# A change to a kernel

A Trainium2 kernel in raw Bass. Each change is traced through the code before it is run; then its result is given, and at the end why.

## The inputs

From the reference program:

~~~python
D_MODEL = 1024
BATCH = 1
SEQ = 1024
DEPTH = 1
DEC_BATCH = 8
DEC_SEQ = 16
PAST_LEN = 256
CHUNK = 64
HEAD_DIM = 64
ATTN_SCALE = HEAD_DIM ** -0.5
NEG_INF = -1e30
EPS = 1e-6
A_HEADS = 8
A_WIDTH = A_HEADS * HEAD_DIM
A_BACK_CHUNKS = 8
A_PAST = A_BACK_CHUNKS * CHUNK
A_BAND = (A_BACK_CHUNKS + 1) * CHUNK
REL_CLIP = 256
REL_SIZE = (CHUNK - 1) + REL_CLIP + 1
B_HEADS = 8
B_KV_HEADS = 2
B_GROUP = B_HEADS // B_KV_HEADS
B_WIDTH = B_HEADS * HEAD_DIM
B_KV_WIDTH = B_KV_HEADS * HEAD_DIM
B_WINDOW = 128
B_BACK_CHUNKS = B_WINDOW // CHUNK
B_PAST = B_BACK_CHUNKS * CHUNK
B_BAND = (B_BACK_CHUNKS + 1) * CHUNK
MIX_WIDTH = A_WIDTH + B_WIDTH
IN_WIDTH = 3 * A_WIDTH + B_WIDTH + 2 * B_KV_WIDTH
PEER_HEADS = 8
N_KEYS = 128
N_EXPERTS = N_KEYS * N_KEYS
PEER_TOPK = 16
D_KEY = 256
D_HALF = D_KEY // 2
PEER_BLOCK = 128
kernel_name = "hymba_chunk_band_swa_peer_stream_step"
_drawn_inputs = setup_inputs
def setup_inputs(seed: int = 0) -> dict:
    key = jax.random.key(seed)
    ks = jax.random.split(key, 20)
    f32 = jnp.float32
    la = min(A_PAST, PAST_LEN)
    lb = min(B_WINDOW, PAST_LEN)
    def nrm(k, shape, scale):
        return jax.random.normal(k, shape, f32) * scale
    return {
        "x_prompt": nrm(ks[0], (BATCH, SEQ, D_MODEL), 1.0),
        "x_sample": nrm(ks[1], (DEC_BATCH, DEC_SEQ, D_MODEL), 1.0),
        "cache_a_k": nrm(ks[2], (DEPTH, DEC_BATCH, la, A_HEADS, HEAD_DIM), 1.0),
        "cache_a_v": nrm(ks[3], (DEPTH, DEC_BATCH, la, A_HEADS, HEAD_DIM), 1.0),
        "cache_b_k": nrm(ks[4], (DEPTH, DEC_BATCH, lb, B_KV_HEADS, HEAD_DIM), 1.0),
        "cache_b_v": nrm(ks[5], (DEPTH, DEC_BATCH, lb, B_KV_HEADS, HEAD_DIM), 1.0),
        "norm1_g": 1.0 + nrm(ks[6], (DEPTH, D_MODEL), 0.02),
        "w_in": nrm(ks[7], (DEPTH, D_MODEL, IN_WIDTH), D_MODEL ** -0.5),
        "rel_bias": nrm(ks[8], (DEPTH, A_HEADS, REL_SIZE), 0.1),
        "sinks": nrm(ks[9], (DEPTH, B_HEADS), 0.5),
        "out_norm_a_g": 1.0 + nrm(ks[10], (DEPTH, A_WIDTH), 0.02),
        "out_norm_b_g": 1.0 + nrm(ks[11], (DEPTH, B_WIDTH), 0.02),
        "w_out": nrm(ks[12], (DEPTH, MIX_WIDTH, D_MODEL), MIX_WIDTH ** -0.5),
        "norm2_g": 1.0 + nrm(ks[13], (DEPTH, D_MODEL), 0.02),
        "w_query": nrm(ks[14], (DEPTH, D_MODEL, PEER_HEADS * D_KEY), D_MODEL ** -0.5),
        "sub_keys": nrm(ks[15], (DEPTH, PEER_HEADS, 2, N_KEYS, D_HALF), D_HALF ** -0.5),
        "expert_u": nrm(ks[16], (DEPTH, N_EXPERTS, D_MODEL), D_MODEL ** -0.5),
        "expert_v": nrm(ks[17], (DEPTH, N_EXPERTS, D_MODEL), PEER_HEADS ** -0.5),
        "norm_f_g": 1.0 + nrm(ks[18], (D_MODEL,), 0.02),
    }
def setup_inputs(seed=0):
    import zlib
    import numpy as np
    out = dict(_drawn_inputs(seed))
    spreads = {}
    factors = {'out_norm_a_g': 9.629, 'out_norm_b_g': 9.61, 'norm2_g': 8.95, 'norm_f_g': 8.414}
    for name, (base, spread) in spreads.items():
        noise = np.random.default_rng([zlib.crc32(name.encode()), seed]).standard_normal(out[name].shape)
        drawn = base * np.exp(spread * noise) if base else spread * noise
        out[name] = __import__('jax').numpy.asarray(drawn.astype(out[name].dtype))
    for name, factor in factors.items():
        out[name] = (out[name] * factor).astype(out[name].dtype)
    return out
~~~

## The kernel

This version passes the check below. Parts that the changes do not touch are left out, as marked.

~~~python
import concourse.bass as bass
from concourse import mybir
from concourse.alu_op_type import AluOpType as ALU
from contextlib import ExitStack
F32 = mybir.dt.float32
U32 = mybir.dt.uint32
BF16 = mybir.dt.bfloat16
ACT = mybir.ActivationFunctionType
AX_X = mybir.AxisListType.X
P = 128
D = 1024
KD = D // P
HD = 64
H = 8
AW = H * HD
NT_PROMPT = 8
NT = 9
W_IN = 3 * AW + AW + 4 * HD
A_BLK = 5
A_KEYS = A_BLK * P
B_KEYS = 2 * P
STREAMS = 8
FR = 16
# ... lines 24 to 30 left out
TOPK = 16
ROWS = [TOPK // (i + 1) for i in range(TOPK)]
CAND = sum(ROWS)
SLOTS = H * TOPK
# ... lines 35 to 37 left out
FOURS = SLOTS // 4
# ... lines 39 to 47 left out
        pe.setdefault(at, []).append(("q", i // 4, i % 4))
        if i % 4 == 3:
            pe.setdefault(at + 1, []).append(("keys", i // 4))
            act.setdefault(at + 1, []).append(("q", i // 4))
            act.setdefault(at + 2, []).append(("keys", i // 4))
    length, spent = sum(STEP_LENGTH[s[0]] for s in SELECTION), 0
    for s in SELECTION:
        dve.setdefault(select_at + spent * select_fours // length, []).append(s)
        spent += STEP_LENGTH[s[0]]
    last = select_at + select_fours
    dve[last - 1].append(("shift",))
    act.setdefault(last, []).append(("gates",))
    dve[last] = [("gates",)]
    pe.setdefault(last + 1, []).extend([("turn_experts",), ("turn_gates",)])
    act.setdefault(last + 2, []).append(("turned",))
    dve[last + 2] = [("turned",)]
    return pe, act, dve
# ... lines 65 to 77 stand in the diff
slot, spent = 0, 0
for s in SELECTION:
    while slot < 7 and spent >= FIRST_SHARE[slot]:
        slot, spent = slot + 1, 0
    FIRST_AT[slot][spent >= FIRST_LEAD[slot]].append(s)
    spent += STEP_LENGTH[s[0]]
ARENA = 56000
V_RING, VB_RING = 6, 3
Z_IN = 3 * AW + P
BLOCKS = (0, 1, 3, 4, 2)
PIECES = range(5)
FILL = ((2, 4), (2, 4), (4, 2), (2, 4), (2, 2), (2, 2), (2, 2), (2, 2))
FILL_SAMPLE = ((2, 6), (2, 6), (2, 6), (2, 6), (2, 6), (0, 0), (0, 0), (0, 0))
def fill(t, m, behind):
    counts = FILL if t + 1 < NT_PROMPT else FILL_SAMPLE
    first = sum(sum(c) for c in counts[:m]) + (counts[m][0] if behind else 0)
    return [(i // KD, i % KD) for i in range(first, first + counts[m][behind])]
def ends(t, m, behind):
    return [k for k, j in fill(t, m, behind) if j == KD - 1]
OUT_ORDER = ((1, 0, 2), (1, 1, 3), (0, 0, 6), (0, 1, 7))
OUT_ORDER_SAMPLE = ((1, 0, 0), (1, 1, 1), (0, 0, 6), (0, 1, 7))
S_A, S_B = slice(0, CA + FR), slice(CA + 2 * FR, CA + 3 * FR + CB)
S_KEYS = S_B.stop
class Chain:
    def __init__(self, eng, sem):
        self.eng, self.sem, self.n = eng, sem, 0
# ... lines 104 to 107 left out
    def mark(self, ins):
        ins.then_inc(self.sem, 1)
        self.n += 1
# ... lines 111 to 116 left out
def invert_rms(dve, ch, r, squares, tmp, width):
    v, q = tmp[:, 0, :], tmp[:, 1, :]
    ch.mark(dve.tensor_scalar(v, squares, 1.0 / width, EPS, ALU.mult, ALU.add))
    ch.mark(dve.reciprocal(r, r))
    ch.settle()
    ch.mark(dve.tensor_tensor(q, r, r, ALU.mult))
    ch.settle()
    ch.mark(dve.tensor_tensor(q, q, v, ALU.mult))
    ch.settle()
    ch.mark(dve.tensor_scalar(q, q, -0.5, 1.5, ALU.mult, ALU.add))
    ch.settle()
    ch.mark(dve.tensor_tensor(r, r, q, ALU.mult))
    ch.settle()
def build(nc, ins, outs):
# ... lines 131 to 133 left out
    h_dram = nc.dram_tensor("h_scratch", (NT * P, D), F32, kind="Internal").ap()
    ctx = ExitStack()
    with ctx:
        def sem(name):
            return ctx.enter_context(nc.semaphore(name))
        PS = ctx.enter_context(nc.psum_tensor("PS", [P, 8, 512], F32))
# ... lines 140 to 142 left out
        arena_t = ctx.enter_context(nc.sbuf_tensor("arena", [P, ARENA], F32))
# ... lines 144 to 146 left out
        top = [0]
        def carve(*shape):
            n = 1
            for s in shape:
                n *= s
            v = arena_t[:, top[0]:top[0] + n]
            top[0] += n
            assert top[0] <= ARENA, top[0]
            if len(shape) == 2:
                v = v.rearrange("p (a b) -> p a b", a=shape[0])
            return v
# ... lines 158 to 160 left out
        shared_top = top[0]
        RING_AT = shared_top
        w_out_sb = carve(KD, D)
        overlay = top[0]
        bias_a_sb = carve(H, A_KEYS)
        bias_b_sb = carve(H, B_KEYS)
        end_overlay = top[0]
        top[0] = overlay
        ckT_sb = [carve(4, CA) for _ in range(2)]
        cv_sb = [carve(2, AW) for _ in range(2)]
        ckbT_sb = [carve(CB) for _ in range(2)]
        cvb_sb = [carve(P) for _ in range(2)]
        vnew_sb = [carve(AW) for _ in range(2)]
        bias_s_sb = carve(2, S_KEYS)
        assert top[0] <= end_overlay, (top[0], end_overlay)
        top[0] = end_overlay
        k_all = carve(4, NT_PROMPT * P)
        kb_all = carve(NT_PROMPT * P)
        STATE_AT = top[0]
        top[0] = end_overlay
        sc_s = [carve(S_KEYS) for _ in range(4)]
        sq_s = carve(KD, P)
        assert top[0] <= STATE_AT
        top[0] = STATE_AT
        x_2 = carve(D)
# ... lines 186 to 203 left out
        EARLY_AT = top[0]
        v_0, vb_0, vb_1 = carve(AW), carve(P), carve(P)
        top[0] += 3
        ROWS_AT = top[0]
        x_sb = [carve(D), carve(D), x_2]
        z = carve(Z_IN)
        xT = carve(KD, P)
        sc = [carve(A_KEYS) for _ in range(4)]
        xn = carve(KD, P)
        v_ring = [v_0] + [carve(AW) for _ in range(V_RING - 1)]
        vb_ring = [vb_0, vb_1, carve(P)]
        xn_flat = xn.rearrange("p a b -> p (a b)")
        PT, OA, OB, OB_SAMPLE, SSQ, UNIT = 4, 6, 2, 7, 5, 7
# ... lines 217 to 219 left out
        w_in_in = [[sem(f"w_in_in{c}_{half}") for half in range(2)] for c in range(5)]
# ... lines 221 to 223 left out
        pool_chain = sem("pool_chain")
# ... lines 225 to 262 left out
        dnm_ready = sem("dnm_ready")
        dsd_ready = sem("dsd_ready")
# ... lines 265 to 268 left out
        dpT_psum = sem("dpT_psum")
        dpT_ready = sem("dpT_ready")
        do_psum = sem("do_psum")
        def a_blocks(t):
            return min(t + 1, A_BLK)
        def b_blocks(t):
            return min(t + 1, 2)
        def has_own(t, m):
            return m < 4 and a_blocks(t) == A_BLK
        def owns(pair):
            return sum(has_own(q // 8, q % 8) for q in range(pair + 1))
        def width(t, m):
            return P * (a_blocks(t) if m < 4 else b_blocks(t))
        def out_place(t, i):
            return (OUT_ORDER if t < NT_PROMPT else OUT_ORDER_SAMPLE)[i]
        def flat(bank):
# ... lines 285 to 319 stand in the diff
        c_left = s_left[:, 0:CAND]
        fv = carve(H, TOPK)
        fi_u = carve(H, TOPK).bitcast(U32)
        fi = carve(H, TOPK)
        eidx = carve(SLOTS)
        gate = carve(SLOTS)
# ... lines 326 to 337 stand in the diff
        h_in = [sem(f"h_in{p}") for p in range(3)]
        rank_ready = sem("rank_ready")
        zeros_ready = sem("zeros_ready")
        pick_ready = sem("pick_ready")
        ss2_ready = sem("ss2_ready")
# ... lines 343 to 349 stand in the diff
        q_ready = sem("q_ready")
        key_psum = sem("key_psum")
        key_ready = sem("key_ready")
        halves_done = sem("halves_done")
        g_shift = sem("g_shift")
        g_exp = sem("g_exp")
        eidx_ready = sem("eidx_ready")
        gate_ready = sem("gate_ready")
        turn_psum = sem("turn_psum")
        gate_T_ready = sem("gate_T_ready")
        routed = sem("routed")
        uv_in = [sem(f"uv_in{s}") for s in range(RING)]
        xb_ready = sem("xb_ready")
        dots_ready = sem("dots_ready")
        gelu_ready = sem("gelu_ready")
        wgt_ready = sem("wgt_ready")
# ... lines 366 to 374 left out
        with nc.Block() as block:
            @block.sync
            def _(sp):
# ... lines 378 to 384 left out
                for c in BLOCKS:
                    cols = slice(512 * c, min(512 * c + 512, W_IN))
                    for half in range(2):
                        ks = slice(4 * half, 4 * half + 4)
# ... lines 389 to 395 left out
                sp.dma_start(sink_sb[:, 0:H], sinks[0:1, :].broadcast_to([P, H])).then_inc(const_in, 16)
# ... lines 397 to 400 left out
                def store_kv(t):
                    sp.wait_ge(z_ready, 5 * t + 5)
                    sample = t == NT_PROMPT
                    rows = slice(0, P) if sample else slice((t - 4) * P, (t - 3) * P)
                    sp.dma_start((ak_s if sample else ak_p)[rows, :], z[:, AW:2 * AW]).then_inc(kv_stored, 16)
                    sp.dma_start((av_s if sample else av_p)[rows, :], v_ring[t % V_RING]).then_inc(kv_stored, 16)
                    if t >= NT_PROMPT - 1:
                        sp.dma_start(bk_s if sample else bk_p, z[:, 3 * AW:Z_IN]).then_inc(kv_stored, 16)
                        sp.dma_start(bv_s if sample else bv_p, vb_ring[t % VB_RING]).then_inc(kv_stored, 16)
                def store_h(t):
                    sp.wait_ge(h_ready, 4 * t + 4)
                    sp.dma_start(h_dram[t * P:(t + 1) * P, :], x_sb[t % 3]).then_inc(h_stored, 16)
                    sp.wait_ge(h_stored, 16 * t + 16)
                def load_keys(b):
                    q = cache_k_in[b % 2]
                    sp.dma_start(ckT_sb[b % 2].rearrange("p a b -> p (a b)"), ckT[b * P:(b + 1) * P, :]).then_inc(q, 16)
                    sp.dma_start(ckbT_sb[b % 2], ckbT[b * P:(b + 1) * P, :]).then_inc(q, 16)
                def load_cached_values(b):
                    q = cache_v_in[b % 2]
                    sp.dma_start(cv_sb[b % 2], cv[b * CA:(b + 1) * CA, :].rearrange("(a p) c -> p a c", p=P)).then_inc(q, 16)
                    sp.dma_start(cvb_sb[b % 2], cvb[b * P:(b + 1) * P, :]).then_inc(q, 16)
                def load_new_values(b):
# ... lines 423 to 436 stand in the diff
                for t in range(NT_PROMPT):
                    if t >= 4:
                        store_kv(t)
                    if t >= 1:
                        store_h(t - 1)
                        if t + 2 < NT:
                            rows = x_prompt[(t + 2) * P:(t + 3) * P, :] if t + 2 < NT_PROMPT else x_sample
                            sp.dma_start(x_sb[(t + 2) % 3], rows).then_inc(x_in[(t + 2) % 3], 16)
                    if t + 2 < NT:
                        load_turned(t + 2)
                sp.dma_start(hb[0], h_dram[0:P, :]).then_inc(h_in[0], 16)
                def load_query_weights(k):
                    cols = slice(512 * k, 512 * k + 512)
                    sp.dma_start(w_query_sb[:, :, cols], w_query.rearrange("(k p) n -> p k n", p=P)[:, :, cols])\
                      .then_inc(w_query_in[k], 16)
                store_kv(NT_PROMPT)
                sp.wait_ge(proj_psum, 5 * NT)
                sp.dma_start(g2_bc, g2[0:1, :].broadcast_to([P, D])).then_inc(g2_in, 16)
                load_query_weights(0)
                sp.dma_start(subk_sb.rearrange("p a b -> p (a b)"), subk).then_inc(subk_in, 16)
                sp.wait_ge(s_read, 16 * NT_PROMPT)
                sp.dma_start(bias_s_sb, bias_s).then_inc(bias_s_in, 16)
                load_keys(0)
                load_cached_values(0)
                load_query_weights(1)
                sp.wait_ge(kv_stored, 16 * 14)
                load_new_values(0)
                load_keys(1)
                load_cached_values(1)
                load_new_values(1)
# ... lines 467 to 473 stand in the diff
                        load_keys(b)
                    if b >= 4:
                        sp.wait_ge(do_psum, b - 3)
                        load_cached_values(b - 2)
                        load_new_values(b - 2)
                store_h(NT_PROMPT)
# ... lines 480 to 486 stand in the diff
                        if t + 2 < NT:
# ... lines 488 to 495 stand in the diff
            def _(pool):
                ch = Chain(pool, pool_chain)
                ch.mark(pool.memset(ident, 0.0))
                ch.settle()
                pool.memset(eps, EPS).then_inc(ident_ready, 1)
                pool.wait_ge(ident_ready, 1)
                pool.affine_select(out=ident, in_=ident, compare_op=ALU.not_equal, fill=1.0, base=0,
                                   pattern=[[-1, P]], channel_multiplier=1).then_inc(ident_ready, 1)
                pool.wait_ge(ident_ready, 2)
                def gain(t):
                    if t == 0:
                        pool.wait_ge(g1_in, 16)
                    pool.wait_ge(xT_loaded, 16 * (t + 1))
                    pool.tensor_tensor(xT, xT, g1_sb.unsqueeze(2).broadcast_to([P, KD, P]), ALU.mult).then_inc(xT_ready, 1)
                gain(0)
                pool.memset(ones, 1.0).then_inc(masks, 1)
                pool.wait_ge(masks, 1)
                pool.memset(qT[:, KD * P:KD * P + FR], 0.0).then_inc(masks, 1)
                pool.wait_ge(masks, 2)
                pool.wait_ge(const_in, 16 * 5)
                pool.memset(bias_a_sb[0:64, :, A_KEYS - 64:A_KEYS], NEG).then_inc(masks, 1)
                pool.wait_ge(masks, 3)
                pool.memset(bias_a_sb[64:P, :, 0:64], NEG).then_inc(masks, 1)
                pool.wait_ge(masks, 4)
                for t in range(1, NT):
                    gain(t)
                pool.wait_ge(kv_stored, 16 * 14)
                pool.wait_ge(wo_psum, 4 * NT_PROMPT)
                pool.iota(rank, pattern=[[1, CAND]], base=0, channel_multiplier=0,
                          allow_small_or_imprecise_dtypes=True).then_inc(rank_ready, 1)
                pool.wait_ge(rank_ready, 1)
                ch.mark(pool.memset(pick, 0.0))
                ch.settle()
# ... lines 529 to 541 stand in the diff
                        n = t * SLOTS + o
                        tok = 32 * (o % 4) + o // 4
                        r = n % RING
                        if n == 0:
                            pool.wait_ge(do_psum, STREAMS)
                            pool.wait_ge(ssq_psum, NT)
                        if n == RING - FIRST_BLOCK:
                            pool.wait_ge(wo_psum, 4 * NT)
                        if n >= RING and (n - RING) % 4 == 0:
                            pool.wait_ge(four_used, (n - RING) // 4 + 1)
                        pool.indirect_dma_start(
                            out=uv[r], out_offset=None, in_=experts,
                            in_offset=bass.IndirectOffsetOnAxis(ap=expert_T[t % 2][:, tok:tok + 1], axis=0))\
                            .then_inc(uv_in[r], 16)
            @block.scalar
            def _(act):
                def norm(t):
# ... lines 559 to 563 left out
                    act.activation(rstd[:, 0:1], ss[:, 0:1], ACT.Sqrt, bias=eps, scale=1.0 / D).then_inc(rms_ready, 1)
# ... lines 565 to 605 left out
                def output(t, g, bank):
# ... lines 607 to 612 left out
                    half = slice(4 * g, 4 * g + 4)
# ... lines 614 to 644 left out
                            act.activation(w, w, ACT.Copy, scale=rcp[:, c:c + 1]).then_inc(dp_ready, 1)
                def route(t, step, k=0):
                    p = t % 2
                    queries_in, keys_in = (Q_FIRST, K_FIRST) if t == 0 else (Q_BANK, K_BANK)
                    if step == "norm":
                        act.wait_ge(h_in[t % 3], 16 * (t // 3) + 16)
                        act.activation(x2 if t else x2T_flat, hb[t % 3], ACT.Square, accum_out=ss2[:, 0:1]).then_inc(ss2_ready, 1)
                        act.wait_ge(ss2_ready, t + 1)
                        act.activation(rstd2[:, 0:1], ss2[:, 0:1], ACT.Sqrt, bias=eps, scale=1.0 / D)\
                           .then_inc(rms2_ready, 1)
                    if step == "x2T":
                        act.wait_ge(x2T_psum, t + 1)
                        act.copy(x2T_flat, flat(PT if t == 0 else Q_BANK)).then_inc(x2T_ready, 1)
                    if step == "q":
                        act.wait_ge(q_psum, 4 * t + k + 1)
                        act.copy(qT2.rearrange("p a b -> p (a b)"), PS[:, queries_in, :]).then_inc(q_ready, 1)
                    if step == "keys":
# ... lines 662 to 669 stand in the diff
                        act.copy(s_sb[:, at:at + 4, :].rearrange("p a b -> p (a b)"), PS[:, keys_in, :])\
                           .then_inc(key_ready, 1)
                    if step == "gates":
                        act.wait_ge(g_shift, t + 1)
                        act.activation(gate, gate, ACT.Exp).then_inc(g_exp, 1)
                    if step == "turned":
                        act.wait_ge(turn_psum, 2 * t + 2)
                        act.copy(gate_T[p], PS[:, keys_in, 0:P]).then_inc(gate_T_ready, 1)
                        act.wait_ge(gate_T_ready, t + 1)
                def squares(t):
                    act.wait_ge(acc_free, t + 1)
                    act.wait_ge(split_ready, 3 * min(t + 3, NT))
                    act.wait_ge(x2T_psum, min(t + 3, NT))
                    act.activation(x2, hb[t % 3], ACT.Square, accum_out=ss2[:, 1:2]).then_inc(ssf_ready, 1)
                    act.wait_ge(ssf_ready, t + 1)
                    act.activation(rstd2[:, 1:2], ss2[:, 1:2], ACT.Sqrt, bias=eps, scale=1.0 / D)\
                       .then_inc(rmsf_ready, 1)
                act.wait_ge(ident_ready, 2)
                norm(0)
# ... lines 689 to 691 left out
                norm(1)
                for t in range(NT_PROMPT):
# ... lines 694 to 708 left out
                    if t + 1 == NT_PROMPT:
                        route(0, "norm")
                    out_rms(t)
                    if t + 2 < NT:
                        norm(t + 2)
# ... lines 714 to 733 left out
                for t in range(NT):
                    for f in range(FOURS):
                        if t + 1 < NT:
                            for step, *k in ACT_AT[t == 0].get(f, ()):
                                route(t + 1, step, *k)
                        if t + 2 < NT:
# ... lines 740 to 749 left out
                        for g in range(4):
                            tok = 32 * g + f
                            act.activation(wz[n % 2][:, g, 31:32], a_gelu[n % 2][:, g:g + 1], ACT.Copy,
                                           scale=gate_T[t % 2][:, tok:tok + 1]).then_inc(wgt_ready, 1)
                squares(NT - 1)
            @block.vector
            def _(dve):
                ch = Chain(dve, dve_chain)
                def norm(t):
# ... lines 759 to 761 left out
                    invert_rms(dve, ch, rstd[:, 0:1], ss[:, 0:1], newton[:, :, 0:1], D)
                    dve.sem_inc(rstd_ready, 1)
                def keys(t):
                    slot = slice(t * P, (t + 1) * P)
# ... lines 766 to 775 left out
                def residual(t, i):
                    group, half, bank = out_place(t, i)
                    cols = slice(512 * half, 512 * half + 512)
# ... lines 779 to 806 left out
                def normalise(t, m):
                    w, pair = width(t, m), slice(2 * m, 2 * m + 2)
                    dve.wait_ge(e_ready, 2 * (8 * t + m) + 2)
                    if m >= 4:
                        dve.wait_ge(es_ready, 4 * t + m - 3)
                        ch.mark(dve.tensor_tensor(den[:, pair], den[:, pair], es[:, 2 * m - 8:2 * m - 6], ALU.add))
                        ch.settle()
                    ch.mark(dve.reciprocal(rcp[:, pair], den[:, pair]))
# ... lines 815 to 834 left out
                def stream_reciprocals(b):
# ... lines 836 to 838 left out
                    ch.mark(dve.tensor_tensor(den[:, 4 * q + 2:4 * q + 4], den[:, 4 * q + 2:4 * q + 4], es[:, 2 * q:2 * q + 2],
# ... lines 840 to 842 left out
                def dot(t, o):
                    n = t * SLOTS + o
                    r = n % RING
                    dve.wait_ge(xb_ready, n + 1)
# ... lines 847 to 849 left out
                    dve.tensor_tensor_reduce(uv[r][:, 0:D], uv[r][:, 0:D], xb(n), 1.0, 0.0, ALU.mult, ALU.add,
                                             a_dot[(n // 4) % 2][:, n % 4:n % 4 + 1]).then_inc(dots_ready, 1)
                def top16(values, left, src, idx):
                    ch.mark(dve.max(values[:, 0:8], src))
                    ch.settle()
                    ch.mark(dve.match_replace(left, values[:, 0:8], src, LOWEST))
                    ch.mark(dve.max_index(idx[:, 0:8], values[:, 0:8], src))
                    ch.settle()
                    ch.mark(dve.max(values[:, 8:16], left))
                    ch.settle()
                    ch.mark(dve.max_index(idx[:, 8:16], values[:, 8:16], left))
                def route(t, step, k=0, h=0):
                    p = t % 2
                    hs = slice(QSP * k, QSP * (k + 1))
                    if step == "norm":
                        if t == 0:
                            dve.wait_ge(g2_in, 16)
                            dve.wait_ge(qkT_psum, 4 * NT)
                            dve.wait_ge(kv_stored, 16 * 14)
                        dve.wait_ge(rms2_ready, t + 1)
# ... lines 870 to 886 stand in the diff
                            dve.wait_ge(key_ready, 4 * t + k + 1)
                            ch.pass_on()
                        top16(sv[:, l, :], s_left, s_sb[:, 4 * (k % 2) + h, :], si_u[:, l, :])
                        ch.settle()
# ... lines 891 to 898 stand in the diff
                        sv4 = sv.rearrange("p (h two) k -> p h two k", two=2)
                        ch.mark(dve.tensor_scalar(si4[:, hs, 0, :], si4[:, hs, 0, :], float(NKEYS), None, ALU.mult))
                        ch.settle()
                        at = 0
                        for i, w in enumerate(ROWS):
                            if w == 1 and i and ROWS[i - 1] == 1:
                                continue
                            m = ROWS.count(1) if w == 1 else 1
                            for dst, v4 in ((cand, sv4), (expert_of, si4)):
                                if w == 1:
                                    a = v4[:, hs, 0, i:i + m]
                                    b = v4[:, hs, 1, 0:1].broadcast_to([P, QSP, m])
                                else:
                                    a = v4[:, hs, 0, i:i + 1].broadcast_to([P, QSP, w])
                                    b = v4[:, hs, 1, 0:w]
                                ch.mark(dve.tensor_tensor(dst[:, hs, at:at + w * m], a, b, ALU.add))
                            at += w * m
                        assert at == CAND
# ... lines 917 to 921 left out
                    if step == "experts":
                        l = QSP * k + h
                        ch.mark(dve.tensor_copy(fi[:, l, :], fi_u[:, l, :]))
                        ch.settle()
                        ch.mark(dve.tensor_tensor(onehot, rank.unsqueeze(1).broadcast_to([P, TOPK, CAND]),
                                                  fi[:, l, :].unsqueeze(2).broadcast_to([P, TOPK, CAND]), ALU.is_equal))
                        ch.settle()
                        ch.mark(dve.tensor_tensor(onehot, onehot,
                                                  expert_of[:, l, :].unsqueeze(1).broadcast_to([P, TOPK, CAND]), ALU.mult))
# ... lines 931 to 934 left out
                    if step == "shift":
                        dve.tensor_tensor(gate.rearrange("p (h k) -> p h k", h=H), fv,
                                          fv[:, :, 0:1].broadcast_to([P, H, TOPK]), ALU.subtract).then_inc(g_shift, 1)
                    if step == "gates":
                        g3 = gate.rearrange("p (h k) -> p h k", h=H)
                        dve.wait_ge(g_exp, t + 1)
                        ch.mark(dve.tensor_reduce(gden, g3, AX_X, ALU.add))
                        ch.settle()
                        ch.mark(dve.reciprocal(gden, gden))
                        ch.settle()
                        dve.tensor_tensor(g3, g3, gden.unsqueeze(2).broadcast_to([P, H, TOPK]), ALU.mult)\
# ... lines 946 to 954 left out
                def finish(t):
# ... lines 956 to 958 left out
                    invert_rms(dve, ch, rstd2[:, 1:2], ss2[:, 1:2], newton2, D)
# ... lines 960 to 962 left out
                norm(0)
                keys(0)
                norm(1)
                dve.wait_ge(const_in, 16 * 5)
                dve.wait_ge(masks, 4)
                for t in range(NT_PROMPT):
# ... lines 969 to 984 left out
                    if t + 1 == NT_PROMPT:
                        route(0, "norm")
                    residual(t, 0)
                    residual(t, 1)
                    if t + 2 < NT:
                        norm(t + 2)
# ... lines 991 to 996 left out
                route(0, "split_high")
                route(0, "split_low")
# ... lines 999 to 1014 left out
                for t in range(NT):
                    for f in range(FOURS):
# ... lines 1017 to 1023 left out
                        if t + 1 < NT:
                            for step, *k in DVE_AT[t == 0].get(f, ()):
                                route(t + 1, step, *k)
                        if t + 2 < NT:
                            for step, *k in DVE_EARLY.get(f, ()):
                                route(t + 2, step, *k)
                collect(NT - 1)
                finish(NT - 1)
            @block.tensor
            def _(pe):
                def tr(bank, k, src):
                    return pe.transpose(PS[:, bank, k * P:(k + 1) * P], src, ident)
                def project(t, k, j):
# ... lines 1037 to 1049 left out
                    mm = pe.matmul(PS[:, UNIT, 0:w], xT[:, j, :], w_in_sb[:, j, 512 * c:512 * c + w],
                                   start=(j == 0), stop=(j == KD - 1))
                    if j == KD - 1:
                        mm.then_inc(proj_psum, 1)
                def turn_qk(t):
# ... lines 1055 to 1058 left out
                    for bank, z0 in ((0, 0), (1, AW), (PT, 2 * AW)):
                        for k in range(4):
                            mm = tr(bank, k, z[:, z0 + k * P:z0 + (k + 1) * P])
                        mm.then_inc(qkT_psum, 1)
# ... lines 1063 to 1065 left out
                def out_squares(t):
                    for g in range(2):
                        pe.wait_ge(sq_ready, 2 * t + g + 1)
                        for k in range(4):
                            squares_of = xn if t < NT_PROMPT else sq_s
                            mm = pe.matmul(PS[:, SSQ, 2 * P + g:2 * P + g + 1], squares_of[:, 4 * g + k, :], ones,
                                           start=(k == 0), stop=(k == 3))
                    mm.then_inc(ssq_psum, 1)
                def scores(t, m):
# ... lines 1075 to 1083 left out
                    for at in range(0, w, 4 * P):
                        n = min(w - at, 4 * P)
                        for h in range(2):
                            rows = slice(64 * h, 64 * h + 64)
                            keys = k_all[rows, m, k0 + at:k0 + at + n] if m < 4 else kb_all[rows, k0:k0 + n]
                            bank = 2 * h + at // (4 * P) if m < 4 else h
                            mm = pe.matmul(PS[:, bank, 0:n], qT[rows, m * P:(m + 1) * P], keys, start=True, stop=True)
                    mm.then_inc(s_psum, 1)
                def turn(t, m):
# ... lines 1093 to 1097 left out
                    for h in range(2):
# ... lines 1099 to 1101 left out
                        for k in range(min(width(t, m) // P, 4)):
                            mm = tr(PT + h, k, sc[2 * (m % 2) + h][:, k * P:(k + 1) * P])
                        mm.then_inc(pT_psum, 1)
                def turn_own(t, m):
                    pe.wait_ge(pT_ready, 2 * (8 * t + m) + 1)
                    for h in range(2):
                        mm = tr(PT, h, sc[2 * (m % 2) + h][:, 4 * P:A_KEYS])
                    mm.then_inc(own_psum, 1)
                def weigh(t, m):
# ... lines 1111 to 1118 left out
                    for k in range(n):
                        for h in range(2):
# ... lines 1121 to 1126 left out
                            mm = pe.matmul(out, v, pT[:, h, k, :], start=(k == 0), stop=(k == n - 1))
                    mm.then_inc(o_psum, 1)
                def out_project(t, i):
# ... lines 1130 to 1135 left out
                    for k in range(4 * group, 4 * group + 4):
                        mm = pe.matmul(PS[:, bank, :], oT[:, k, :], w_out_sb[:, k, 512 * half:512 * half + 512],
                                       start=(k % 4 == 0), stop=(k % 4 == 3))
                    mm.then_inc(wo_psum, 1)
                def stream_scores(b):
# ... lines 1141 to 1149 left out
                    fr = slice(b * FR, (b + 1) * FR)
                    for c0, n, rhs, chunk in ((0, CA, lambda rows, j: ckT_sb[p][rows, j, :], 0),
                                              (CA, FR, lambda rows, j: k_new[rows, j, fr], 0),
                                              (CA + 2 * FR, FR, lambda rows, j: kb_new[rows, fr], 4),
                                              (CA + 3 * FR, CB, lambda rows, j: ckbT_sb[p][rows, :], 4)):
                        for j in range(4):
                            for r in range(2):
                                rows, q0 = slice(64 * r, 64 * r + 64), (chunk + j) * P + b * FR
                                mm = pe.matmul(PS[32 * j:32 * j + 32, r, c0:c0 + n], qT[rows, q0:q0 + 2 * FR],
                                               rhs(rows, j), start=True, stop=True)
                    mm.then_inc(ds_psum, 1)
# ... lines 1161 to 1171 left out
                def stream_values(b):
# ... lines 1173 to 1177 left out
                    for j in range(4):
                        at = slice(j * P + b * FR, j * P + b * FR + FR)
                        for i in range(3):
                            for r in range(2):
                                head = slice((2 * j + r) * HD, (2 * j + r + 1) * HD)
                                v = cv_sb[p][:, i, head] if i < 2 else vnew_sb[p][0:FR, head]
                                w = pT[:, r, i, 32 * j:32 * j + FR] if i < 2 else pT[0:FR, r, 3, 32 * j:32 * j + FR]
                                pe.matmul(PS[64 * r:64 * r + 64, OA, at], v, w, start=(i == 0), stop=(i == 2))
                    for i in range(2):
                        for r in range(2):
                            head = slice(r * HD, (r + 1) * HD)
                            out = PS[64 * r:64 * r + 64, OB_SAMPLE, :].rearrange("p (g t) -> p g t", g=4)[:, :, b * FR:b * FR + FR]
                            rows = slice(0, P) if i == 0 else slice(32, 32 + FR)
                            v = cvb_sb[p][:, head] if i == 0 else vnew_sb[p][rows, head]
                            w = pT[rows, r, 2 + i, :].rearrange("p (g t) -> p g t", g=4)[:, :, 0:FR]
                            mm = pe.matmul(out, v, w, start=(i == 0), stop=(i == 1))
                    mm.then_inc(do_psum, 1)
                def spread_x(n):
                    t, o = n // SLOTS, n % SLOTS
                    if t >= NT:
                        return
                    if n == 0:
                        pe.wait_ge(routed, 1)
# ... lines 1201 to 1213 stand in the diff
                    if c == 0:
                        pe.wait_ge(wgt_ready, 4 * n + 4)
                        if f == 0 and t:
                            pe.wait_ge(acc_free, t)
                        if n == 0:
                            pe.wait_ge(h_ready, 4 * NT)
                    for g in range(4):
                        r = (4 * n + g) % RING
                        mm = pe.matmul(PS[32 * g:32 * g + 32, ACC + c, :], wz[n % 2][:, g, 31 - f:63 - f],
                                       uv[r][:, D + 512 * c:D + 512 * c + 512], start=(f == 0), stop=(f == FOURS - 1))
                    if c == 1:
                        mm.then_inc(four_used, 1)
                def route(t, step, k=0, l=0):
                    queries_in, keys_in = (Q_FIRST, K_FIRST) if t == 0 else (Q_BANK, K_BANK)
                    if step == "x2T":
                        pe.wait_ge(x2_ready, t + 1)
                        bank = Q_BANK
                        if t == 0:
                            bank = PT
                            pe.wait_ge(qT_ready, 2 * NT)
                            pe.wait_ge(kT_ready, 2 * NT)
# ... lines 1235 to 1238 left out
                        for j in range(KD):
                            mm = tr(bank + j // 4, j % 4, x2[:, j * P:(j + 1) * P])
                        mm.then_inc(x2T_psum, 1)
                    if step == "q":
# ... lines 1243 to 1251 left out
                        for j in range(KD):
                            mm = pe.matmul(PS[:, queries_in, l * P:(l + 1) * P], w_query_sb[:, j, c:c + P], x2T[:, j, :],
                                           start=(j == 0), stop=(j == KD - 1))
                        if l == 3:
                            mm.then_inc(q_psum, 1)
                    if step == "keys":
# ... lines 1258 to 1262 left out
                        for l in range(4):
                            mm = pe.matmul(PS[:, keys_in, l * P:(l + 1) * P], qT2[:, l, :], subk_sb[:, 4 * k + l, :],
                                           start=True, stop=True)
                        mm.then_inc(key_psum, 1)
# ... lines 1267 to 1278 left out
                for t in range(NT_PROMPT):
                    for m in range(8):
                        if m < 7:
                            scores(t, m + 1)
                        for k, j in fill(t, m, 0):
# ... lines 1284 to 1287 left out
                        for k, j in fill(t, m, 1):
# ... lines 1289 to 1305 left out
                for b in range(STREAMS):
                    if b + 1 < STREAMS:
                        stream_scores(b + 1)
                    if b:
                        stream_values(b - 1)
                    stream_turn(b)
                    if b < 4:
                        route(0, "keys", b)
                    if b < 3:
                        for l in range(4):
                            route(0, "q", b + 1, l)
                stream_values(STREAMS - 1)
                out_squares(NT_PROMPT)
                out_project(NT_PROMPT, 0)
                route(0, "turn_experts")
                out_project(NT_PROMPT, 1)
# ... lines 1322 to 1328 stand in the diff
                    for f in range(FOURS):
                        n = t * FOURS + f
                        spread_x(4 * n + 2)
                        spread_x(4 * n + 3)
                        spread_x(4 * n + 4)
                        spread_x(4 * n + 5)
                        weigh_experts(n, 0)
                        weigh_experts(n, 1)
                        if t + 1 < NT:
                            for step, *k in PE_AT[t == 0].get(f, ()):
                                route(t + 1, step, *k)
                        if t + 2 < NT:
                            for step, *k in PE_EARLY.get(f, ()):
                                route(t + 2, step, *k)
def kernel(x_prompt, x_sample, cache_a_k, cache_a_v, cache_b_k, cache_b_v, norm1_g, w_in, rel_bias, sinks,
           out_norm_a_g, out_norm_b_g, w_out, norm2_g, w_query, sub_keys, expert_u, expert_v, norm_f_g):
    import numpy as np
# ... lines 1346 to 1397 left out
    for name, a in arrays.items():
        a = np.ascontiguousarray(a)
        sent[f"in_{name}"] = a
        ins.append(nc.dram_tensor(f"in_{name}", a.shape, mb.dt.from_np(a.dtype), kind="ExternalInput").ap())
# ... lines 1402 to 1409 left out
~~~

## The check

Each version is built for the chip and then run in the instruction-level simulator with its race detector on. The run must end, and the outputs must be finite and agree with the reference within bounds. A version can fail by a data race, a semaphore race, a deadlock, NaN or inf, wrong values, a read of memory that it has not written, or a refusal by the build. The simulator fills memory that was never written with NaN and refuses most reads of bytes that still belong to an earlier tile. The race detector takes semaphore waits and drains, with what follows from them, as order. Queue order serves between TensorE's matmuls and transposes, except in the row-tile case below; on another engine it does not order a compute instruction's write after an earlier compute instruction's read, whatever the distance. It also counts as data races, when nothing orders them, two engines on one PSUM bank and 32-partition quadrant, reads included; two matmuls from different row tiles of one tiling mode into one bank and quadrant; and two Pool instructions in which different Q7 cores both read or both write the same 16 partitions, the cores being counted from each operand's start partition. A wait on an engine's compute instruction covers its earlier compute instructions. Most reads of SBUF or PSUM bytes last written under another tensor's name are refused, padding included.

## Change 1, to the kernel above

~~~diff
--- before.py
+++ after.py
@@ -65,13 +65,14 @@
 PE_AT, ACT_AT, DVE_AT = {}, {}, {}
 PE_AT[False], ACT_AT[False], DVE_AT[False] = schedule([-1] + [f for f in range(19) if f % 5 != 3], 4, 21)
 del PE_AT[False][-1]
+DVE_AT[False][0], DVE_AT[False][1] = [("split_high",)], [("split_low",)]
 PE_AT[True], ACT_AT[True], DVE_AT[True] = schedule([2 + 5 * (i // 4) + i % 4 // 2 for i in range(16)], 5, 21)
 PE_AT[True][1] = [("x2T",)]
 ACT_AT[True][0], ACT_AT[True][2] = [("norm",)], [("x2T",)]
 DVE_AT[True][0], DVE_AT[True][1] = [("norm",)], [("split_high",), ("split_low",)]
 PE_EARLY = {30: [("x2T",)], 31: [("q", 0, 0)]}
 ACT_EARLY = {29: [("norm",)], 31: [("x2T",)]}
-DVE_EARLY = {29: [("norm",)], 30: [("split_high",)], 31: [("split_low",)]}
+DVE_EARLY = {29: [("norm",)]}
 FIRST_SHARE = (20, 26, 26, 10, 10, 10, 10, 48)
 FIRST_LEAD = (0, 6, 6, 6, 6, 6, 6, 0)
 FIRST_AT = {b: ([], []) for b in range(8)}
@@ -285,35 +286,34 @@
             return PS[:, bank:bank + 2, :].rearrange("p a b -> p (a b)")
         uv = [arena_t[:, RING_AT + 2 * D * ((r + FIRST_BLOCK) % RING):][:, 0:2 * D] for r in range(RING)]
         assert STATE_AT == RING_AT + 2 * D * RING
-        def carve_x3():
-            words = carve(2 * D)
-            return words[:, 0:D], words.bitcast(BF16).rearrange("p (g c) -> p g c", g=4)
+        def carve_parts():
+            return [carve(D // 2).bitcast(BF16) for _ in range(3)]
         top[0] = STATE_AT
         hb_1, hb_2 = carve(D), carve(D)
-        _, x3_1 = carve_x3()
+        parts_1 = carve_parts()
         gf_bc = carve(D)
         expert_T1 = carve(SLOTS).bitcast(U32)
         gate_T1 = carve(SLOTS)
         a_dot = [carve(4) for _ in range(2)]
         a_gelu = [carve(4) for _ in range(2)]
         wz = [carve(4, 63) for _ in range(2)]
-        assert top[0] == ROWS_AT, (top[0], ROWS_AT)
+        assert top[0] <= ROWS_AT, (top[0], ROWS_AT)
+        top[0] = ROWS_AT
         hb_0 = carve(D)
         s_sb = carve(8, P)
-        s_flat = s_sb.rearrange("p a b -> p (a b)")
         x2 = carve(D)
         qT2 = carve(2 * QSP, P)
         s_left = carve(P)
         g2_bc = carve(D)
         x2T = carve(KD, P)
         x2T_flat = x2T.rearrange("p a b -> p (a b)")
-        left_0, x3_0 = carve_x3()
+        parts_0 = carve_parts()
         rank = carve(CAND)
         shared = carve(TOPK * CAND + 2 * H * CAND)
         onehot = shared[:, 0:TOPK * CAND].rearrange("p (a b) -> p a b", b=CAND)
         cand = shared[:, TOPK * CAND:(TOPK + H) * CAND].rearrange("p (a b) -> p a b", b=CAND)
         expert_of = shared[:, (TOPK + H) * CAND:].rearrange("p (a b) -> p a b", b=CAND)
-        parts3 = [shared[:, 512 * c:512 * c + 512].bitcast(BF16) for c in range(3)]
+        left = shared[:, 0:D]
         sv = carve(16, TOPK)
         si_u = carve(16, TOPK).bitcast(U32)
         si = carve(16, TOPK)
@@ -326,12 +326,12 @@
         expert_T = [carve(SLOTS).bitcast(U32), expert_T1]
         gate_T = [carve(SLOTS), gate_T1]
         gden = carve(H)
-        pick = carve(16).bitcast(BF16)
+        pick = carve(P // 2).bitcast(BF16)
         ss2 = carve(2)
         rstd2 = carve(2)
         newton2 = carve(2, 1)
         hb = [hb_0, hb_1, hb_2]
-        x3 = [x3_0, x3_1]
+        parts = [parts_0, parts_1]
         ACC, Q_BANK, K_BANK = 0, 6, 7
         g2_in = sem("g2_in")
         gf_in = sem("gf_in")
@@ -343,7 +343,6 @@
         rms2_ready = sem("rms2_ready")
         x2_ready = sem("x2_ready")
         split_ready = sem("split_ready")
-        x3_in = [sem(f"x3_in{p}") for p in range(2)]
         x2T_psum = sem("x2T_psum")
         x2T_ready = sem("x2T_ready")
         q_psum = sem("q_psum")
@@ -423,14 +422,6 @@
                     q, fr = cache_v_in[b % 2], slice(b * FR, (b + 1) * FR)
                     sp.dma_start(vnew_sb[b % 2][0:FR, :], av_s[fr, :]).then_inc(q, 16)
                     sp.dma_start(vnew_sb[b % 2][32:32 + FR, 0:P], bv_s[fr, :]).then_inc(q, 16)
-                def spread(t):
-                    sp.wait_ge(split_ready, 3 * t + 3)
-                    if t >= 2:
-                        sp.wait_ge(xb_ready, SLOTS * (t - 1))
-                    for c in range(3):
-                        for g in range(4):
-                            sp.dma_start(x3[t % 2][32 * c:32 * c + 32, g, :], parts3[c][32 * g:32 * g + 32, :])\
-                              .then_inc(x3_in[t % 2], 16)
                 def store(t):
                     sp.wait_ge(y_ready, t + 1)
                     sp.dma_start(y_p[t * P:(t + 1) * P, :] if t < NT_PROMPT else y_s, hb[t % 3]).then_inc(y_stored, 16)
@@ -467,7 +458,6 @@
                 load_query_weights(2)
                 load_query_weights(3)
                 store_h(NT_PROMPT - 1)
-                spread(0)
                 for b in range(2, STREAMS + 2):
                     if b < STREAMS:
                         sp.wait_ge(ds_psum, b - 1)
@@ -480,7 +470,6 @@
                 for t in range(1, 3):
                     sp.dma_start(hb[t], h_dram[t * P:(t + 1) * P, :]).then_inc(h_in[t], 16)
                 sp.dma_start(gf_bc, gf[0:1, :].broadcast_to([P, D])).then_inc(gf_in, 16)
-                spread(1)
                 for t in range(NT):
                     if t >= 1:
                         store(t - 1)
@@ -488,8 +477,6 @@
                             sp.wait_ge(y_stored, 16 * t)
                             sp.dma_start(hb[(t + 2) % 3], h_dram[(t + 2) * P:(t + 3) * P, :])\
                               .then_inc(h_in[(t + 2) % 3], 16)
-                    if t + 2 < NT:
-                        spread(t + 2)
                 store(NT - 1)
                 sp.wait_ge(y_stored, 16 * NT)
             @block.gpsimd
@@ -529,13 +516,9 @@
                 for i, z in enumerate(wz):
                     pool.memset(z, 0.0).then_inc(zeros_ready, 1)
                     pool.wait_ge(zeros_ready, i + 1)
-                for c in range(3):
-                    if c:
-                        pool.wait_ge(pick_ready, c)
-                    rows = slice(32 * c, 32 * c + 32)
-                    pool.affine_select(out=pick[rows, :], in_=pick[rows, :], compare_op=ALU.not_equal, fill=1.0,
-                                       base=0, pattern=[[-1, 32]], channel_multiplier=1).then_inc(pick_ready, 1)
-                pool.wait_ge(pick_ready, 3)
+                pool.affine_select(out=pick, in_=pick, compare_op=ALU.not_equal, fill=1.0, base=0,
+                                   pattern=[[-1, P]], channel_multiplier=1).then_inc(pick_ready, 1)
+                pool.wait_ge(pick_ready, 1)
                 for t in range(NT):
                     pool.wait_ge(routed, t + 1)
                     for o in range(SLOTS):
@@ -662,8 +645,6 @@
                         act.wait_ge(key_psum, 4 * t + k + 1)
                         if t == 0 and k == 0:
                             act.wait_ge(h_stored, 16 * NT_PROMPT)
-                        if t and k == 0:
-                            act.wait_ge(split_ready, 3 * t + 3)
                         if 4 * t + k >= 2:
                             act.wait_ge(halves_done, 4 * t + k - 1)
                         at = 4 * (k % 2)
@@ -870,17 +851,16 @@
                         invert_rms(dve, ch, rstd2[:, 0:1], ss2[:, 0:1], newton2, D)
                         dve.scalar_tensor_tensor(out=x2, in0=hb[t % 3], scalar=rstd2[:, 0:1], in1=g2_bc,
                                                  op0=ALU.mult, op1=ALU.mult).then_inc(x2_ready, 1)
-                    left = s_flat if t else left_0
                     if step == "split_high":
                         dve.wait_ge(x2_ready, t + 1)
-                        dve.tensor_copy(parts3[0], x2).then_inc(split_ready, 1)
+                        dve.tensor_copy(parts[p][0], x2).then_inc(split_ready, 1)
                         dve.wait_ge(split_ready, 3 * t + 1)
-                        ch.mark(dve.tensor_tensor(left, x2, parts3[0], ALU.subtract))
+                        ch.mark(dve.tensor_tensor(left, x2, parts[p][0], ALU.subtract))
                     if step == "split_low":
                         ch.settle()
-                        dve.tensor_copy(parts3[1], left).then_inc(split_ready, 1)
+                        dve.tensor_copy(parts[p][1], left).then_inc(split_ready, 1)
                         dve.wait_ge(split_ready, 3 * t + 2)
-                        dve.tensor_tensor(parts3[2], left, parts3[1], ALU.subtract).then_inc(split_ready, 1)
+                        dve.tensor_tensor(parts[p][2], left, parts[p][1], ALU.subtract).then_inc(split_ready, 1)
                     if step == "halves":
                         l = 4 * k + h
                         if h == 0:
@@ -891,8 +871,6 @@
                         if h == 3:
                             dve.sem_inc(halves_done, 1)
                     if step == "sums":
-                        if k == 0:
-                            dve.wait_ge(x3_in[p], 16 * 12 * (t // 2 + 1))
                         ch.mark(dve.tensor_copy(si[:, 4 * k:4 * k + 4, :], si_u[:, 4 * k:4 * k + 4, :]))
                         ch.settle()
                         si4 = si.rearrange("p (h two) k -> p h two k", two=2)
@@ -1201,13 +1179,14 @@
                         pe.wait_ge(gate_T_ready, 1)
                         pe.wait_ge(sso_ready, NT)
                     if o == 0:
-                        pe.wait_ge(x3_in[t % 2], 16 * 12 * (t // 2 + 1))
+                        pe.wait_ge(split_ready, 3 * t + 3)
                     if n >= 2:
                         pe.wait_ge(dots_ready, n - 1)
-                    g, j = o % 4, o // 4
+                    tok = 32 * (o % 4) + o // 4
                     for c in range(2):
-                        mm = pe.matmul(PS[:, 2 + 2 * (n % 2) + c, :], pick[0:96, j:j + 1].broadcast_to([96, P]),
-                                       x3[t % 2][0:96, g, 512 * c:512 * c + 512], start=True, stop=True)
+                        for k in range(3):
+                            mm = pe.matmul(PS[:, 2 + 2 * (n % 2) + c, :], pick[:, tok:tok + 1].broadcast_to([P, P]),
+                                           parts[t % 2][k][:, 512 * c:512 * c + 512], start=(k == 0), stop=(k == 2))
                     mm.then_inc(xb_ready, 1)
                 def weigh_experts(n, c):
                     t, f = n // FOURS, n % FOURS
@@ -1322,7 +1301,7 @@
                 out_project(NT_PROMPT, 2)
                 out_project(NT_PROMPT, 3)
                 route(0, "turn_gates")
-                pe.wait_ge(pick_ready, 3)
+                pe.wait_ge(pick_ready, 1)
                 spread_x(0)
                 spread_x(1)
                 for t in range(NT):
~~~

### Trace

1. Hunks in order.
- Schedule: `split_high`/`split_low` move from `DVE_EARLY` 30, 31 (tile t+2) to `DVE_AT[False]` 0, 1 (tile t+1).
- Carving: `carve_x3` (2048 words) becomes `carve_parts` (three 512-word bf16 views); the ROWS_AT assert becomes `<=`; `left = shared[:, 0:D]`; `s_flat`, `parts3` go; `pick` grows from 16 to 64 words.
- `x3_in`, `spread` and its three calls go.
- Pool: one `affine_select` over all of `pick`; `pick_ready` ends at 1.
- ACT "keys": the `split_ready` wait goes.
- DVE splits write `parts[p]` and `left`; the "sums" wait on `x3_in` goes.
- PE `spread_x`: waits `split_ready >= 3t+3`; three accumulating matmuls per bank 2..5.

2. Does the assignment overwrite schedule entries? `schedule(..., 4, 21)` fills `dve` from key 4 to 24, then 25 and 27. Keys 0 and 1 are free. Tile 0 splits at the explicit `route(0, ...)` calls, tile 1 at `DVE_AT[True][1]`, tiles 2..8 at f = 0, 1 of loop trips 1..7. Each tile gets three increments in tile order, 27 in all. The self-waits 3t+1 and 3t+2 match.

3. Space and operands. `parts_1` is 512 words smaller, so the assert holds and `top[0] = ROWS_AT` restores the base. Above it the net change is −512 + 48. `shared` holds 16·50 + 2·8·50 = 1600 words (CAND = 16+8+5+4+3+2+2+2+8 = 50), so `left` at 1024 fits. `pick` is [128, 128] bf16, memset whole before the select; tok runs 0..127. Both matmul operands are bf16 SBUF on 128 partitions, and the output is 512 fp32, one bank. `start` at k = 0 clears that bank, and c = 0, 1 use different banks. The one-hot column picks row tok of each part; the three rows sum to x2[tok]. All views belong to `arena`, so names agree.

4. Does the moved split read x2 before it is overwritten? Norm of tile u writes x2 at DVE f = 29 of trip u−2; the split reads it at f = 0, 1 of trip u−1. ACT `squares(t)` overwrites x2 and waits `split_ready >= 3*min(t+3, NT)`. For squares(0) that is 9, the end of tile 2's split, now issued at DVE trip 1, f = 1. ACT norm(u+1) writes x2 at f = 29 of trip u−1, after ACT "gates" at f = 25 waited on `g_shift`, which DVE raises after the split. Ordered.

5. Does the later count 9 deadlock? squares(0) needs `acc_free >= 1`, so it belongs to trip 1 or later. Its call site (lines 740 to 749) and those of `collect`/`finish` (1017 to 1023) are left out. DVE reaches `split_high` after the f = 0 dots of trip 1 and `split_low` after the f = 1 dots, n = 132..135. Those need `xb_ready >= 136`. PE at four n = 32 issues spread_x(130..133), then weigh_experts(32), then spread_x(134..137). weigh_experts(32) waits `wgt_ready >= 132`, the ACT copies of trip 1, f = 0, and `acc_free >= 1`. If squares(0) stands ahead of ACT's f = 0 copies, the cycle closes: ACT waits 9, DVE waits xb 135, PE waits wgt 132. If it stands after them and `finish(0)` comes after DVE f = 1, no cycle forms. The printed lines do not place it. The new DVE keys are 0 and 1, and the printed tail shows `collect` before `finish`.

6. PE's new wait: spread_x with o = 0 for tile t is issued at f = 31 of trip t−1 (4n+4 = 128t). The split came at f = 0, 1 of that trip, so the wait is met. For t = 0 it follows route(0) splits, for t = 1 `DVE_AT[True][1]`. `split_ready` comes only from DVE, one increment order.

7. Write of `parts[p]` against PE reads of tile u−2. The removed `spread` held `xb_ready >= SLOTS*(t-1)`. For u = 2 the last reader is spread_x(127), marked xb_ready = 128. `dot(0, 127)` waits `xb_ready >= 128` on DVE in trip 0, before trip 1's split. The same holds for u = 8 with 896. Covered, given the dots of trip t−1 precede trip t in the queue. For `parts_1`, first written in trip 0, f = 1, the address lies over x_2-era state; DVE's dots wait on xb_ready, behind `routed` and `sso_ready >= NT`. Whether `parts_1` touches what out_project reads depends on the layout in lines 186 to 203, left out; DVE's own `residual` for the sample tile precedes and waits in lines 779 to 806.

8. Removed ACT wait: it kept `s_sb` writes behind the use of `s_flat` as `left`. The split no longer touches `s_sb`, so nothing depends on it.

9. `left` now overlaps `onehot` (words 0..799) and `cand` (800..1199). Write of `left` after the prior selection's reads: `split_high` waits `split_ready >= 3t+1`, raised by the `tensor_copy` just before; a wait on an engine's compute instruction covers its earlier compute instructions. Closed. The reverse: the last read of `left` is `tensor_tensor(parts[p][2], left, ...)`, which raises only `split_ready` to 3t+3, and DVE waits only to 3t+2. The next writes are `cand` in "sums" and `onehot` in "experts". Between them stand "halves": `top16` marks `dve.max` and calls `ch.settle()`, and "sums" itself marks a `tensor_copy` and settles before the cand writes. Those later DVE instructions, once waited on, cover the subtract. Closed by the `ch.settle()` after the `si` copy. The removed `x3_in` wait guarded DMA reads of `parts3` that no longer exist.

10. Tile 0 addresses. `parts_0` starts where `left_0` did: from ROWS_AT, 1024·3 + qT2 + 128 + 1024 + 1024; with qT2 at 512 words (one bank copy) that is 5760..7296. The old x_sb pair takes 0..2048, z 2048..3712, xT 3712..4736, sc 4736..7296. So `parts_0` lies over `sc[1..3]`, ending at xn's start, and `shared` moves to 7346..8946, over xn (7296..8320), v_ring[1] (8320..8832) and the first 114 words of v_ring[2]. `left` covers 7346..8370: xn and 50 words of v_ring[1]. Before, `shared` sat at 7858..9458 and the split wrote it too, so xn 7858..8320 and v_ring[1] were already written there; new are xn 7346..7858 and `rank` at 7296..7346. xn is read by out_squares for t < 8 and possibly aliased use in lines left out. Pool's iota waits `wo_psum >= 32`, behind out_squares(7) on PE only if issued earlier. The split follows the final residuals at lines 991 to 996, left out. `sc` was already written by `left_0` at 5760..6784; 6784..7296 is now written by DVE, after its tile 7 residual waits on PE. v_ring[1] holds tile 7, stored under `kv_stored >= 224`, which route(0, "norm") waits for; tile 8 uses v_ring[2] at 8832..9344.

11. Shifted tail. `sv` now starts at 8946, over v_ring[2]; `cand`/`expert_of` covered that region earlier. `pick` and others shift down by 512 into v_ring/vb_ring space, behind Pool's `kv_stored` and `wo_psum` waits. ss2, rstd2 move 464 words down: tail end was near 9458+256·3+128·3+128·4+…≈11150, now about 10690, within v_ring[5] (10368..10880) rather than vb_ring[2] (10880..11008) or beyond. Exactly: fi ends 10098, eidx..gate_T end 10610, gden 10618, pick 10682, ss2 10682..10684. ACT route(0, "norm") writes ss2 in trip t = 7. v_ring[5] holds tile 5, read by weigh(7) and stored at store_kv(5). Before: ss2 at 10618+512+16 = 11146, past vb_ring[2]'s end 11008, free memory.

12. That write is ordered? route(0, "norm") on ACT follows tile 7's attention steps; `h_in[0]` wait follows SP's store_h(6). PE's weigh(7) reads are probably covered by o_psum waits in left-out lines. The DMA read of v_ring[5] by store_kv(5) is covered by a `kv_stored` wait; ACT's printed norm has none. z is rewritten for tiles 6..8 only after those stores, and projection waits propagate to ACT through the tile 6, 7 chain. Tile 8's values need tiles only through caches. Head columns 314..315 of v_ring[5] belong to head 4 (m = 2), finished well before.

13. Weighing. No fault is certain on printed lines. The possible ones are the cycle of step 5 and the ss2 overlap of step 12, both decided by left-out lines. The riskiest new access is the `cand` write over `left`, closed by the `ch.settle()` in "sums". The forecast is a pass.

Verdict before the run: it passes the check (chance of passing: 62 in 100).

### Result

The version failed with a data race.

~~~text
RaceCondition: Single-core race (core 0)
WRITE(arena) without proper synchronization with prior op READ(arena) which is DVE instruction #760, but this WRITE is only synchronized with DVE instructions through #747.
Prior Instruction I-9279 : DVE TensorTensor wait:S[dnm_ready]>=1 out=[dt.float32@arena_set+44021:[[56000, 128], [1, 2]]] in=[dt.float32@arena_set+43975:[[56000, 128], [1, 2]], dt.float32@arena_set+43944:[[56000, 128], [1, 2]]] op=AluOpType.add  update:S[dsd_ready]++1
Current Instruction I-290 :  PL Memset wait:S[pool_chain]>=2 out=[dt.float32@arena_set+43792:[[56000, 128], [1, 252]]] mode=Const constant=0  update:S[zeros_ready]++1
~~~

## Trying a fix

Pool's memset of `wz[0]`, 252 words at 43792, meets DVE instruction #760, which reads 43975 and 43944; Pool is ordered only behind DVE #747. `carve_parts` takes 1536 words where `carve_x3` took 2048, so `wz` ends at 44296, 512 below ROWS_AT (44808), under the relaxed assert. EARLY_AT is 44808 − 771 = 44037; `wz[0]` now reaches 245 words below it, into state still used by the sample streams. Pool's waits on `kv_stored` and `wo_psum` precede that use's end. Restoring the 512 words keeps `wz` off this state without delaying Pool. The same slip after `parts_0` moves `pick` and `ss2` onto `v_ring[5]`; since `pick` grew by 48 words, 464 words there return `ss2` to its old address. A full 512 would reach 56008, past ARENA.

~~~diff
--- before.py
+++ after.py
@@ -292,4 +292,5 @@
         hb_1, hb_2 = carve(D), carve(D)
         parts_1 = carve_parts()
+        top[0] += D // 2
         gf_bc = carve(D)
         expert_T1 = carve(SLOTS).bitcast(U32)
@@ -309,4 +310,5 @@
         x2T_flat = x2T.rearrange("p a b -> p (a b)")
         parts_0 = carve_parts()
+        top[0] += D // 2 - 48
         rank = carve(CAND)
         shared = carve(TOPK * CAND + 2 * H * CAND)
~~~

`wz[0]` returns to 44304, above EARLY_AT, and everything carved after `parts_1` regains its old address. The upper carving ends at 55960 of 56000, with `ss2` where it was and `pick` beyond `vb_ring[2]`. `left` stays within words near the old `parts3`. The remaining risk is the later split: `squares` waits for nine splits' increments, and its left-out call site could close a cycle, which the early race would have hidden. A pass is somewhat likelier than not. Chance of passing: 66 in 100.

The patched version passed the check.

The run confirms that the simulator's check passes; the patched version was not run on a chip. The first gap cures the fault and gives up 512 words, but no overlap and no part of the change. The second gap, of 464 words, is not proven necessary. Not everything carved after `parts_1` regains its old address: the buffers from `rank` to `gden`, and the start of `pick`, lie 48 words lower than before the change. "nine splits' increments" holds only from `squares(6)` on: `squares(0)` waits for nine increments from three splits. Padding just before `wz` would also return `wz` to its old address, but would leave `gf_bc` to `a_gelu` 512 words lower; that was not run.

## Why change 1 failed

The rule comes from the message: an engine's write needs a wait, or a drain with what follows from it, that covers another engine's earlier read. Before the change, Pool's waits sufficed because `wz` lay over `v_0`, `vb_0` and `vb_1`, which hold tiles 6, 6 and 7 last. A chip could be harmed too: the Trainium skill (Trainium Architecture — The Big Picture) says engines are ordered only by semaphores, so live values could be zeroed, or written into `wz[0]` after its zeroing.

The trace in hindsight. Step 3 closed the lower region with "the assert holds and `top[0] = ROWS_AT` restores the base". It assumed that a smaller carve is harmless below `ROWS_AT`. No step recomputed the addresses of `gf_bc`, `expert_T1`, `gate_T1`, `a_dot`, `a_gelu` or `wz`; step 7 looked only at `parts_1`, and steps 10 to 12 only above `ROWS_AT`. Step 13 therefore left the `wz` memset out of its list of possible faults and forecast a pass.

The printed sizes suffice to find the shift: the old `==` assert put `wz` in the last 504 words below `ROWS_AT`, inside the 771 that start at `EARLY_AT`. The names of the buffers hit are left out.

The sums in steps 10 and 11 recount correctly, given 512 words for `qT2`. But what step 10 calls new in `xn` was already overlaid by `x3_0` and the old `rank`; the writer there is new. The schedule behind step 5's possible cycle stands unchanged in the patched version, which passed. The `ss2` overlap of step 12 does not: the patch moved `ss2` away, so its run does not settle whether that overlap was ordered.

To carry over. When a change resizes one carve in an overlaid arena, above all when it loosens an `==` layout assert to `<=`, recompute the address of every later buffer up to the next reset of `top[0]`. For each, check that the waits before its first write cover the last use of what it now overlays.
